# A change to a kernel

A Trainium2 kernel in Tile. Each change is traced through the code before it is run; then its result is given, and at the end why.

## The inputs

From the reference program:

~~~python
D_MODEL = 1024
BATCH = 1
SEQ = 512
DEPTH = 1
PLE_DIM = 256
RMS_EPS = 1e-6
ROPE_THETA = 10000.0
RET_HEADS = 8
RET_DK = D_MODEL // RET_HEADS
RET_DV = 2 * RET_DK
RET_CHUNK = 128
RET_QK_W = RET_HEADS * RET_DK
RET_V_W = RET_HEADS * RET_DV
NSA_HEADS = 16
NSA_GROUPS = 2
NSA_HPG = NSA_HEADS // NSA_GROUPS
NSA_DH = 64
NSA_Q_W = NSA_HEADS * NSA_DH
NSA_KV_W = NSA_GROUPS * NSA_DH
NSA_GATE_W = 3 * NSA_HEADS
CMP_LEN = 32
CMP_STRIDE = 16
CMP_HIDDEN = 256
SEL_BLOCK = 64
SEL_TOPN = 8
WINDOW = 512
NSA_QBLOCK = 64
FORCE_SCORE = 1e6
NEG_INF = -1e30
MLP_HIDDEN = 4 * D_MODEL
IN_SPLITS = [RET_QK_W, RET_QK_W, RET_V_W, RET_V_W, NSA_Q_W] + [NSA_KV_W] * 6 + [NSA_GATE_W]
D_IN = sum(IN_SPLITS)
kernel_name = "hybrid_retention_nsa_gated_block"
_drawn_inputs = setup_inputs
def setup_inputs(seed: int = 0) -> dict:
    key = jax.random.key(seed)
    ks = jax.random.split(key, 24)
    nrm = lambda k, shape, fan_in: jax.random.normal(k, shape, jnp.float32) * (fan_in ** -0.5)
    gain = lambda k, shape: 1.0 + 0.02 * jax.random.normal(k, shape, jnp.float32)
    L = DEPTH
    offs = jax.random.randint(ks[2], (BATCH, 1), 0, 1024, dtype=jnp.int32)
    return {
        "x": jax.random.normal(ks[0], (BATCH, SEQ, D_MODEL), jnp.float32),
        "p": jax.random.normal(ks[1], (DEPTH, BATCH, SEQ, PLE_DIM), jnp.float32),
        "positions": offs + jnp.arange(SEQ, dtype=jnp.int32)[None, :],
        "norm_mix_g": gain(ks[3], (L, D_MODEL)),
        "w_in": nrm(ks[4], (L, D_MODEL, D_IN), D_MODEL),
        "ret_gn_g": gain(ks[5], (L, RET_V_W)),
        "w_ret_o": nrm(ks[6], (L, RET_V_W, D_MODEL), RET_V_W),
        "cmp_pe_k": 0.1 * jax.random.normal(ks[7], (L, CMP_LEN, NSA_DH), jnp.float32),
        "cmp_k_w1": nrm(ks[8], (L, CMP_LEN * NSA_DH, CMP_HIDDEN), CMP_LEN * NSA_DH),
        "cmp_k_w2": nrm(ks[9], (L, CMP_HIDDEN, NSA_DH), CMP_HIDDEN),
        "cmp_pe_v": 0.1 * jax.random.normal(ks[10], (L, CMP_LEN, NSA_DH), jnp.float32),
        "cmp_v_w1": nrm(ks[11], (L, CMP_LEN * NSA_DH, CMP_HIDDEN), CMP_LEN * NSA_DH),
        "cmp_v_w2": nrm(ks[12], (L, CMP_HIDDEN, NSA_DH), CMP_HIDDEN),
        "w_nsa_o": nrm(ks[13], (L, NSA_Q_W, D_MODEL), NSA_Q_W),
        "w_merge_gate": nrm(ks[14], (L, D_MODEL, 2 * D_MODEL), D_MODEL),
        "w_out": nrm(ks[15], (L, D_MODEL, D_MODEL), D_MODEL),
        "norm_mlp_g": gain(ks[16], (L, D_MODEL)),
        "w_mlp_up": nrm(ks[17], (L, D_MODEL, MLP_HIDDEN), D_MODEL),
        "w_mlp_down": nrm(ks[18], (L, MLP_HIDDEN, D_MODEL), MLP_HIDDEN),
        "norm_ple_g": gain(ks[19], (L, D_MODEL)),
        "w_ple_gate": nrm(ks[20], (L, D_MODEL, D_MODEL), D_MODEL),
        "w_ple_proj": nrm(ks[21], (L, PLE_DIM, D_MODEL), PLE_DIM),
        "norm_final_g": gain(ks[22], (D_MODEL,)),
    }
def setup_inputs(seed=0):
    import zlib
    import numpy as np
    out = dict(_drawn_inputs(seed))
    spreads = {}
    factors = {'norm_mix_g': 4.362,
     'ret_gn_g': 8.0,
     'cmp_pe_k': 22.559,
     'cmp_pe_v': 30.16,
     'norm_mlp_g': 12.611,
     'norm_ple_g': 200.0,
     'norm_final_g': 22.487,
     'w_ple_gate': 21.688,
     'p': 8.0,
     'w_ple_proj': 8.0}
    for name, (base, spread) in spreads.items():
        noise = np.random.default_rng([zlib.crc32(name.encode()), seed]).standard_normal(out[name].shape)
        drawn = base * np.exp(spread * noise) if base else spread * noise
        out[name] = __import__('jax').numpy.asarray(drawn.astype(out[name].dtype))
    for name, factor in factors.items():
        out[name] = (out[name] * factor).astype(out[name].dtype)
    return out
~~~

## The kernel

This version passes the check below. Parts that the changes do not touch are left out, as marked.

~~~python
from contextlib import ExitStack
import numpy as np
import concourse.bass as bass
import concourse.tile as tile
from concourse import mybir
F32 = mybir.dt.float32
F32R = mybir.dt.float32r
I32 = mybir.dt.int32
AF = mybir.ActivationFunctionType
ALU = mybir.AluOpType
AX = mybir.AxisListType
PSUM = bass.MemoryType.PSUM
P = 128
S = 512
D = 1024
KT = D // P
NH = 8
NQ = 4
EPS = 1e-6
NEG = -1e30
GELU_C = 0.7978845608028654
MAGIC = 1.5 * 2.0**23
MAGIC_HI = 1.5 * 2.0**33
TWO_PI_1 = 6.28125
TWO_PI_2 = 0.00193500518798828125
TWO_PI_3 = 6.283185307179586 - TWO_PI_1 - TWO_PI_2
HALF_SHUFFLE = [(j + 16) % 32 for j in range(32)]
C_ID, C_CADD, C_C01 = 0, 128, 256
C_INVR, C_SGNR, C_INVN, C_SGNN = 288, 289, 291, 292
C_COLS = 294
G_MIX, G_MLP, G_PLE, G_GN = 0, 8, 16, 24
class Piece:
    def __init__(self, src, n=1024, width=512, keep=None, mark=0):
        self.src, self.n, self.width = src, n, width
# ... lines 35 to 40 stand in the diff
                w = self.n // len(self.src)
                sp.dma_start(self.raw[:, i * w : (i + 1) * w], x)
        else:
            sp.dma_start(self.raw, self.src)
    def parts(self, c0=0, c1=None):
        return [(self, i) for i in range(c0 // self.width, -(-(c1 or self.n) // self.width))] if self.width else [(self, 0)]
    def cols(self, c0, c1):
        i = c0 // self.width
        c = slice(c0 - i * self.width, c1 - i * self.width)
        return self.hi[i][:, c], self.lo[i][:, c]
class Item:
    def __init__(self, cost, pe=None, post=None, parts=(), look=None, apart=False, eager=False):
        self.cost, self.pe, self.post, self.parts = cost, pe, post, tuple(parts)
        self.apart = apart
        self.eager = eager
        self.look = (4 - len(self.parts) if self.parts else 0) if look is None else look
def weave(a, b):
    ta, tb = sum(i.cost for i in a) or 1, sum(i.cost for i in b) or 1
    out, ca, cb = [], 0.0, 0.0
    a, b = list(a), list(b)
    while a or b:
        if not b or (a and ca / ta <= cb / tb):
            ca += a[0].cost
            out.append(a.pop(0))
        else:
            cb += b[0].cost
            out.append(b.pop(0))
    return out
class Op:
    def __init__(self, eng, cost, fn, deps=(), prio=0.0, take=(), give=()):
        self.eng, self.cost, self.fn, self.deps, self.prio = eng, cost, fn, [d for d in deps if d], prio
        self.take, self.give = tuple(take), tuple(give)
        self.end = None
def arrange(ops, rings):
# ... lines 75 to 77 left out
    slot, out = {}, []
    ops = list(ops)
    while ops:
        best = None
        for i, op in enumerate(ops):
            t, ok = free[op.eng], True
            for d in op.deps:
                if d.end is None:
# ... lines 86 to 90 left out
            for tag in op.take:
                k = len(ring[tag]) - rings[tag]
                if k >= 0:
                    if ring[tag][k] is None:
# ... lines 95 to 97 left out
            if ok and (best is None or (t, op.prio) < best[:2]):
                best = t, op.prio, i
        t, _, i = best
# ... lines 101 to 112 left out
def _layer_kernel(ctx, tc, a, out):
    nc = tc.nc
    pe, act, dve, pool, sp = nc.tensor, nc.scalar, nc.vector, nc.gpsimd, nc.sync
    ctx.enter_context(tc.manual_schedule())
    open_pools = {}
    P_ = {}
    def open_(name, **kw):
        g = tc.tile_pool(name=name, reuse_waits="tile", **kw)
        P_[name] = g.__enter__()
        open_pools[name] = g
        return P_[name]
    def close(*names):
        for n in names:
            open_pools.pop(n).__exit__(None, None, None)
    const = open_("const", bufs=1)
    wp = open_("wp", bufs=2)
    sm = open_("sm", bufs=2)
    dram = open_("dram", bufs=1, space=bass.MemoryType.DRAM)
    psp = open_("psp", bufs=1, space=PSUM)
    def bank(tag, shape=(P, S)):
        return psp.tile(list(shape), F32, tag=tag, name="ps_" + tag, bufs={"s": 2, "t": 2}.get(tag, 1))
    psp.tile([P, 2 * S], F32, tag="s", name="ps_s", bufs=2)
    order, pieces_ = [], []
    deferred = []
    done, issued = set(), [0]
    def issue(p):
        if p.keep:
            if p.raw is None:
                p.raw = P_[p.keep].tile([P, p.n], F32, name=f"raw_{p.keep}_{p.mark}")
                p.load(sp)
        elif p.raw is None:
            assert pieces_[issued[0]] is p
            issued[0] += 1
            p.raw = wp.tile([P, p.n], F32, tag="raw", name="raw", bufs=3)
            p.load(sp)
    def split(n, low=True, eng=dve):
        split_part(*order[n], low, eng)
# ... lines 150 to 155 stand in the diff
            return
        issue(p)
        if not p.width:
            return
        c = slice(i * p.width, min((i + 1) * p.width, p.n))
        if i not in p.hi:
            p.hi[i] = part_tile(p, i, c, "hi")
            act.activation(p.hi[i], p.raw[:, c], AF.Copy)
        if low and i not in p.lo:
            p.lo[i] = part_tile(p, i, c, "lo")
            eng.tensor_tensor(p.lo[i], p.raw[:, c], p.hi[i].bitcast(F32), op=ALU.subtract)
            if c.stop == p.n and not p.keep:
                used(p)
    def used(p):
        done.add(p)
        while issued[0] < len(pieces_) and (issued[0] < 3 or pieces_[issued[0] - 3] in done):
            issue(pieces_[issued[0]])
    def defer(fn):
        deferred.append(fn)
    def run(items):
        for it in items:
            order.extend(it.parts)
        for p, _ in order:
            if p not in pieces_ and not p.keep:
                pieces_.append(p)
        n = 0
        for it in items:
            for _ in it.parts:
                if not it.apart:
                    split(n, eng=pool if order[n][1] in order[n][0].other else dve)
                n += 1
            if it.pe:
                it.pe()
            for p, _ in it.parts:
                if not p.width and not p.keep:
                    used(p)
            if it.post and it.eager:
                it.post()
            ahead, j = it.look, n
            while ahead and j < len(order) and (order[j][0].raw is not None or order[j][0].keep):
                ahead -= bool(order[j][0].width)
                split(j, ahead > 0, pool if order[j][1] in order[j][0].other else dve)
                j += 1
            if it.pe and it.cost > 0.25:
                for fn in [deferred.pop(0) for _ in range(len(deferred))]:
                    fn()
            if it.post and not it.eager:
                it.post()
    def mm3(ps, sh, sl, mh, ml, first, last, again=False):
        pe.matmul(ps, sh, mh, start=first, stop=False, skip_group_check=again)
        pe.matmul(ps, sh, ml, start=False, stop=False, skip_group_check=again)
        pe.matmul(ps, sl, mh, start=False, stop=last, skip_group_check=again)
    def dense(tag, pieces, xs, post, nsub=2, off=0):
        st = {}
        get, nk = xs
        mats = [(pieces[(k + off) // 8], (k + off) % 8 * P, k) for k in range(nk)]
        its, seen = [], set()
        for part in np.array_split(np.arange(nk), nsub):
            mine = [mats[i] for i in part]
            new = []
            for p, c, _ in mine:
                for q in p.parts(c, c + P):
# ... lines 218 to 220 left out
            def go(mine=mine):
# ... lines 222 to 224 left out
                for p, c, k in mine:
                    mm3(st["ps"], *p.cols(c, c + P), *x[k], k == 0, k == nk - 1)
            fin = (lambda: post(st["ps"])) if part[-1] == nk - 1 else None
            its.append(Item(0.65 * len(mine), go, fin, new))
        return its
    def rsqrt(v, n, tag, eng=dve):
# ... lines 231 to 235 left out
        def then(o, x, c, op, z):
            if eng is pool:
# ... lines 238 to 250 left out
    def parts(pool_, t, tag, name, late=False, **kw):
        hi = pool_.tile(list(t.shape), F32R, tag=tag + "h", name=name + "h", **kw)
        lo = pool_.tile(list(t.shape), F32R, tag=tag + "l", name=name + "l", **kw)
        act.activation(hi, t, AF.Copy)
        low = lambda: dve.tensor_tensor(lo, t, hi.bitcast(F32), op=ALU.subtract)
        if late:
            defer(low)
        else:
            low()
        return hi, lo
    T = {"blk": {}}
# ... lines 262 to 269 left out
    pp_dram = dram.tile([P, NQ, D], F32, name="pp_dram")
    wb, sums = {}, {}
    for name in ("w_mlp_up", "w_mlp_down"):
        wb[name] = a[name].rearrange("(q i) k (j c) -> i j q k c", i=2, j=2)
        sums[name] = {x: dram.tile([16, P, S], F32, name=f"{x}_{name}") for x in ("s1", "s2", "s3", "s4")}
    def sum_steps(chunks):
        copies, adds = [], {}
        for c, (name, q0) in enumerate(chunks):
            q = slice(q0, q0 + 2)
            w = lambda i, j: wb[name][i, j, q].rearrange("q k c -> k q c")
            t = {x: v[q].rearrange("q k c -> k q c") for x, v in sums[name].items()}
# ... lines 281 to 284 left out
    def token_rstd(accs, tag, where="t"):
        def sums():
            ps = bank(where)
            for t in range(NQ):
                for i, acc in enumerate(accs):
                    pe.matmul(ps[:, 2 * t : 2 * t + 2], T[acc][:, t * P : (t + 1) * P], ones[:, 0:2], start=i == 0, stop=i == len(accs) - 1)
            T["ss"] = ps
        def after():
            v = sm.tile([P, NQ], F32, tag=tag + "v", name="v")
            dve.tensor_scalar(v, T["ss"][:, 0 : 2 * NQ].rearrange("p (t o) -> p t o", o=2)[:, :, 0], 1.0 / D, EPS, op0=ALU.mult, op1=ALU.add)
            T[tag] = rsqrt(v, NQ, tag)
        return Item(0.3, sums, after)
    def over_partitions(tag, dst, where="t"):
        def go():
# ... lines 299 to 301 left out
        return Item(0.9, go, lambda: act.activation(dst(), T["bc"], AF.Copy))
    items = []
    add = items.append
    def tables():
        H = S // 2
        def angles():
            ang, kk, kh = T["tb"] = [*(P_["n1"].tile([P, S], F32, name=f"tb{i}") for i in range(2)), P_["nx"].tile([P, S], F32, tag="nr1", name="tb2")]
            dve.tensor_copy(kk[:, 0:H], T["pos_i"])
            for i, ci in enumerate((C_INVN, C_INVR)):
                dve.tensor_scalar_mul(ang[:, i * H : (i + 1) * H], kk[:, 0:H], cst[:, ci : ci + 1])
# ... lines 312 to 326 left out
        def ends(n, name, cs, o):
            ang, kk, _ = T["tb"]
            s_ = slice(n * H, n * H + H)
            r_ = slice(64 * o, 64 * o + 64)
            for i in range(2):
                x_ = slice(64 * i, 64 * i + 64)
                c_ = slice(H * i, H * i + H)
                act.activation(T["sin_" + name][r_, c_], ang[x_, s_], AF.Sin, scale=cst[x_, cs + o : cs + o + 1])
                act.activation(T["cos_" + name][r_, c_], kk[x_, s_], AF.Sin, bias=half_pi[x_], scale=-1.0)
# ... lines 336 to 338 left out
    def load_positions(t):
        for i in range(2):
            sp.dma_start(t[64 * i : 64 * i + 64], a["positions"][:, i * (S // 2) : (i + 1) * (S // 2)].broadcast_to([64, S // 2]))
# ... lines 342 to 345 left out
    def start():
# ... lines 347 to 362 left out
        for k in range(2):
            sp.dma_start(pT[:, k, :], a["pT"][:, k, :])
            if k == 0:
                issue(w_pp[0])
        for k in range(0, KT, 2):
            sp.dma_start(xT[:, k : k + 2, :], a["xT"][:, k : k + 2, :])
        issue(w_pp[1])
        sp.dma_start(cst, a["consts"])
        sp.dma_start(gains, a["gains"])
# ... lines 372 to 376 left out
        for k in range(2):
            T["p"].append(parts(ap, pT[:, k, :], f"p{k}", "p"))
            split_part(w_pp[0], k)
        T["acc"] = ap.tile([P, S], F32, name="acc")
# ... lines 381 to 385 left out
    def square_x(k):
        sq = T["acc"] if k == 0 else P_["a0"].tile([P, S], F32, tag="sq", name="sq", bufs=2)
        act.activation(sq, T["xT"][:, k, :], AF.Square)
        if k:
            dve.tensor_tensor(T["acc"], T["acc"], sq, op=ALU.add)
    add(Item(0, start))
    for nh in range(2):
        for t in range(NQ):
            def go(nh=nh, t=t):
# ... lines 395 to 397 left out
                for k in range(2):
                    mm3(T["pp"], T["p"][k][0][:, q], T["p"][k][1][:, q], *w.cols(k * S, (k + 1) * S), k == 0, k == 1)
            def post(nh=nh, t=t):
# ... lines 401 to 408 left out
                else:
                    act.activation(sb, T["pp"], AF.Copy, scale=0.5)
                sp.dma_start(pp_dram[:, t, nh * S : (nh + 1) * S], sb)
            early = {(0, 0): w_pp[0].parts(), (0, 2): w_pp[1].parts(), (1, 1): [(w_nv[0], 0), (w_nv[0], 1)]}
            add(Item(1.3, go, post, early.get((nh, t), ()), 0))
            if (nh, t) == (0, 3):
                bc = over_partitions("n0", lambda: T["rb"])
                add(token_rstd(("acc", "acc_b"), "n0"))
            elif (nh, t) == (1, 1):
                add(bc)
    def make_h(k):
        if k < KT:
            t = T["ht", k] = P_["a0"].tile([P, S], F32, tag="ht", name="ht", bufs=3)
            dve.scalar_tensor_tensor(t, T["xT"][:, k, :], gains[:, G_MIX + k : G_MIX + k + 1], T["rb"], op0=ALU.mult, op1=ALU.mult)
            act.activation(T["h"][k][0], t, AF.Copy)
# ... lines 424 to 427 left out
    def round_consts():
        act.activation(ident_r, ident, AF.Copy)
        act.activation(mask_r, T["mask"], AF.Copy)
    def rope_nsa(ps, scale=1.0, add=True):
# ... lines 432 to 434 left out
        dve.scalar_tensor_tensor(t1, ps, scale, T["cos_n"], op0=ALU.mult, op1=ALU.mult)
        dve.scalar_tensor_tensor(t2, t2, scale, T["sin_n"], op0=ALU.mult, op1=ALU.mult)
# ... lines 437 to 440 left out
    def post_nv():
        vcat = T["vcat"]
        for t in range(NQ):
            pv = T["nv"][t]
            vv = pv[:, 0:256].rearrange("p (r g d) -> p r g d", r=2, g=2)
            act.activation(vcat[:, :, :, t, 0:64], vv, AF.Copy)
            act.activation(gate[:, t, :], pv[:, 256:NV], AF.Tanh, scale=0.5)
            dve.tensor_tensor(vcat[:, :, :, t, 64:128], vv, vcat[:, :, :, t, 0:64].bitcast(F32), op=ALU.subtract)
        dve.tensor_scalar(gate, gate, 0.5, 0.5, op0=ALU.mult, op1=ALU.add)
    for k in range(KT):
        add(Item(0, None, lambda k=k: make_h(k + 2) if k + 2 <= KT else None))
        def go(k=k):
            if k == 0:
                T["nv"] = [bank(x, (P, NV)) for x in ("d", "v", "s", "s")]
            w = w_nv[k // 3].cols(k % 3 * NV, (k % 3 + 1) * NV)
# ... lines 456 to 458 left out
        add(Item(1.5, go, post_nv if k == KT - 1 else None, w_nv[k // 3].parts(k % 3 * NV, (k % 3 + 1) * NV) if k > 1 else (), 2))
    def cmp_start():
# ... lines 461 to 464 left out
        sp.dma_start(T["pes"], a["cmp_pe"])
        sp.dma_start(T["w2"], a["cmp_w2"])
        T["mask"] = n1.tile([P, 256], F32, tag="gl1", name="mask")
        sp.dma_start(T["mask"], a["mask"])
# ... lines 469 to 474 left out
    def load_cmp(i, c):
        p = w_cmp[i][c]
        p.raw = T["o_ret"][:, 2 * c : 2 * c + 2, :].rearrange("p a b -> p (a b)")
        sp.dma_start(p.raw, p.src)
# ... lines 479 to 490 left out
    def post_vc(ps):
        for g in range(2):
            r_ = slice(64 * g, 64 * g + 64)
            act.activation(T["dup"][1][0:64, g, :], ps[r_], AF.Copy)
            act.activation(T["dup"][1][64:128, g, 0 : S - 1], ps[r_, 1:], AF.Copy)
# ... lines 496 to 498 left out
    def take_kc(t1):
        for g in range(2):
            r_ = slice(64 * g, 64 * g + 64)
            act.activation(T["dup"][0][0:64, g, :], t1[r_], AF.Copy)
            act.activation(T["dup"][0][64:128, g, 0 : S - 1], t1[r_, 1:], AF.Copy)
    def post_key(br):
# ... lines 505 to 507 left out
        def take(t1):
            for g in range(2):
# ... lines 510 to 514 left out
                act.activation(d1[r_], src, AF.Copy)
                act.activation(d1[o_], src, AF.Copy)
# ... lines 517 to 523 left out
    def compress(i):
        w1 = w_cmp[i]
        st = {}
        its = []
        for c2 in range(2):
            def go(c2=c2):
                if c2 == 0:
                    st["pc"] = bank("st"[i])
                for c in (2 * c2, 2 * c2 + 1):
                    for j in range(4):
                        jj = 4 * c + j
                        r0 = 64 * (j % 2)
                        pe.matmul(st["pc"][r0 : r0 + 62, 0:256], T["blk"][i][:, jj, 0:62], w1[c].raw[:, j * 256 : (j + 1) * 256], start=jj < 2, stop=jj >= 14)
            def post(c2=c2):
# ... lines 538 to 543 left out
                pc = st["pcs"] = n1.tile([64, 256], F32, tag="pcs", name="pcs")
                act.activation(pc[0:62], st["pc"][64:126, 0:256], AF.Copy)
                dve.tensor_tensor(pc[0:62], pc[0:62], st["pc"][0:62, 0:256], op=ALU.add)
                pc = pc[0:62]
                sq = st["sq"] = n1.tile([64, 256], F32, tag="gl1", name="gl1")
                act.activation(sq[0:62], pc, AF.Square)
                dve.tensor_scalar(sq[0:62], sq[0:62], 0.044715, 1.0, op0=ALU.mult, op1=ALU.add)
                dve.tensor_tensor(sq[0:62], sq[0:62], pc, op=ALU.mult)
            its.append(Item(1.8, go, post, w1[2 * c2].parts() + w1[2 * c2 + 1].parts(), eager=True))
        def gelu():
            sq = st["sq"]
            gl = st["gl"] = P_["n1"].tile([64, 256], F32, tag="gl2", name="gl2")
            act.activation(sq[0:62], sq[0:62], AF.Tanh, scale=GELU_C)
# ... lines 557 to 576 left out
        def store():
            p2 = st["p2"]
            if i == 0:
                for g in range(2):
                    k1, k2 = T["kc1"][g], T["kc2"][g]
                    c = slice(31 * g, 31 * g + 31)
                    act.activation(k1[:, 0:31], p2[:, 0, c], AF.Copy, scale=0.0625)
                    dve.scalar_tensor_tensor(k2[:, 0:31], p2[:, 0, c], 0.0625, k1[:, 0:31].bitcast(F32), op0=ALU.mult, op1=ALU.subtract)
                    act.activation(k1[:, 31:32], ones[:, 0:1], AF.Copy, scale=0.0)
                    act.activation(k2[:, 31:32], ones[:, 0:1], AF.Copy, scale=0.0)
            else:
                vcmp = T["vcmp"]
                act.activation(vcmp.rearrange("p g c -> p (g c)"), cst[:, 0:256], AF.Copy, scale=0.0)
                act.activation(vcmp[0:31, :, 0:64], p2[0:31], AF.Copy, scale=0.5)
                dve.scalar_tensor_tensor(vcmp[0:31, :, 64:128], p2[0:31], 0.5, vcmp[0:31, :, 0:64].bitcast(F32), op0=ALU.mult, op1=ALU.subtract)
                act.activation(vcmp[32:64], vcmp[0:32].bitcast(F32), AF.Copy)
# ... lines 593 to 599 left out
    R = [dict() for _ in range(NH)]
    def rope_ret(h, which):
        def post(ps):
# ... lines 603 to 610 left out
            R[h][which] = parts(rw, t1, "r" + which, "r" + which, late=True)
        return post
    def head_dense(h):
        its = []
# ... lines 615 to 617 left out
        for e in range(2):
            def post_g(ps, e=e):
                th = P_["rw"].tile([P, S], F32, tag="t3", name="th")
                act.activation(th, ps, AF.Tanh, scale=0.5)
# ... lines 622 to 624 left out
        def post_v():
            vh = P_["rw"].tile([P, NQ, 256], F32R, tag="vh", name="vh")
            vl = P_["rw"].tile([P, NQ, 256], F32R, tag="vl", name="vl")
            for i in range(2):
                act.activation(vh[:, 2 * i : 2 * i + 2, :], R[h]["pv"][i], AF.Copy)
# ... lines 630 to 635 left out
        for k2 in range(4):
            def go(k2=k2):
                if k2 == 0:
                    R[h]["pv"] = [bank("d", (P, 2, 256)), bank("v", (P, 2, 256))]
                if k2 == 2:
                    R[h]["dec"] = P_["rw"].tile([P, S], F32, tag="dec", name="dec")
                    sp.dma_start(R[h]["dec"], a["decay"][h])
                for t in range(NQ):
                    q = slice(t * P, (t + 1) * P)
                    for k in (2 * k2, 2 * k2 + 1):
                        w = wv[k // 4].cols(k % 4 * 256, (k % 4 + 1) * 256)
                        mm3(R[h]["pv"][t // 2][:, t % 2, :], T["h"][k][0][:, q], T["h"][k][1][:, q], *w, k == 0 and t % 2 == 0, k == KT - 1 and t % 2 == 1)
            its.append(Item(2.6, go, post_v if k2 == 3 else None, [(wv[k2 // 2], k2 % 2)]))
# ... lines 649 to 651 left out
    def head_core(h):
        r = R[h]
        r["in"] = []
        its = []
        def inner(m2):
            def go():
                r["pi"] = [bank("t"), bank("t")]
                for i in range(2):
                    mb = 2 * m2 + i
# ... lines 661 to 663 left out
            def post():
                for i in range(2):
                    mb = 2 * m2 + i
# ... lines 667 to 669 left out
                    r["in"].append(parts(P_["rw"], t[:, :n], f"in{mb}", "in", late=True))
            return Item(0.8, go, post)
        its += [inner(0), inner(1)]
        def go():
# ... lines 674 to 691 left out
            on = r["on"] = P_["rw"].tile([P, NQ, 256], F32, tag="on", name="on")
# ... lines 693 to 696 left out
        its.append(Item(3.3, go, post))
# ... lines 698 to 702 left out
        def gated():
            r["ret"] = []
            for e in range(2):
# ... lines 706 to 710 left out
                act.activation(hi, t, AF.Copy, scale=0.5)
                defer(lambda lo=lo, hi=hi, t=t: dve.scalar_tensor_tensor(lo, t, 0.5, hi.bitcast(F32), op0=ALU.mult, op1=ALU.subtract))
                r["ret"].append((hi, lo))
        its.append(Item(0.9, turn, gated, eager=h == NH - 1))
        return its
    def ret_out(pr):
        its = []
        for n2 in range(KT // 2):
            p = Piece(a["w_ret_o"][pr, n2])
            for i in range(2):
                n = 2 * n2 + i
                def post(ps, n=n):
                    o = T["o_ret"][:, n, :]
                    if pr == 0:
                        act.activation(o, ps, AF.Copy)
# ... lines 726 to 729 left out
    def mixed(dense_items, core_items, at=(2, 4, 5, 8)):
        o, core, n = [], dict(zip(at, core_items)), 0
        for it in dense_items:
            o.append(it)
            if it.cost > 2:
# ... lines 735 to 744 left out
    items += [vc[0], tb[0], vc[1], Item(0, lambda: close("a0")), Item(0, ret_start), tb[1], v0[0], tb[2], v0[1], tb[3], v0[2], tb[4], b1[0]]
    items += [v0[3], tb[5], b1[1], Item(0, None, round_consts), kc[0], tb[6], kc[1], tb[7], ks[0], c1[0], ks[1], kw[0], c1[1], kw[1], c1[2], b0[0]]
    items += [sil0, g0[0], b0[1], g0[1], c1[3], g0[2], c0[0], g0[3], c1[4], c0[1], qk0[0], c0[2], qk0[1], c0[3], qk0[2], qk0[3], c0[4]]
# ... lines 748 to 753 left out
    def among(its, steps):
        o, n = [], 0
        for i, it in enumerate(its):
            o.append(it)
# ... lines 758 to 761 left out
    for h in range(1, NH):
        its = among(mixed(head_dense(h), head_core(h - 1)), folds_[len(folds_) * (h - 1) // 6 : len(folds_) * h // 6])
        if h == 1:
            its.append(Item(0, lambda: close("n1")))
        items += its
        if h % 2 == 0:
            items += ret_out(h // 2 - 1)
    q_cat = [None] * 4
    def q_rope(quad, pr, ps):
# ... lines 771 to 775 left out
        def hi():
            if pr == 0:
                q_cat[quad] = P_["q"].tile([P, 4, S], F32R, tag="q", name="qcat")
            for o in range(2):
                r_ = slice(64 * o, 64 * o + 64)
                act.activation(q_cat[quad][r_, 2 * pr + o, :], st["t"][r_], AF.Copy)
# ... lines 782 to 796 left out
    items += mixed(sum((q_items(i, "dvdt"[i]) for i in range(4)), []), head_core(NH - 1), (2, 3, 4, 7))
    add(Item(0, lambda: close("rw")))
    items += ret_out(3)
    def att_start():
# ... lines 801 to 806 left out
        act.activation(T["pch"][64:128], T["h"][0][0][64:128].bitcast(F32), AF.Copy, scale=0.0)
    add(Item(0, att_start))
    class Unit:
# ... lines 810 to 826 left out
        def scores(self, j):
            qc = q_cat[self.quad]
            k1, k2 = T["kc1"][self.g], T["kc2"][self.g]
            if j == 0:
                self.begin()
                if self.qt == 3:
                    self.pc = bank("t", (P, 4, 32))
                    for i in range(4):
                        pe.matmul(self.pc[:, i, :], qc[:, i, self.qs], k1[:, 0:32], start=True, stop=False)
                        pe.matmul(self.pc[:, i, :], qc[:, i, self.qs], k2[:, 0:32], start=False, stop=True)
# ... lines 837 to 847 left out
        def maxima(self, j):
# ... lines 849 to 852 left out
            elif j == 0:
                dve.tensor_tensor(self.sc, self.pc, cadd.unsqueeze(1).broadcast_to([P, 4, 32]), op=ALU.add)
# ... lines 855 to 881 left out
        def scale(self, i):
# ... lines 883 to 889 left out
        def high_c(self):
            act.activation(T["pch"][0:32], self.ptc[0:32], AF.Copy)
# ... lines 892 to 901 left out
        def high(self, i):
            hi = P_["aw"].tile([P, S], F32R, tag="pth", name="pth", bufs=2)
            act.activation(hi, self.t[i], AF.Copy)
# ... lines 905 to 915 left out
        def take_low(self):
            self.ol = P_["aw"].tile([64, S], F32, tag="ol", name="ol")
            act.activation(self.ol, self.po[64:128], AF.Copy)
# ... lines 919 to 924 left out
        def ops(self, index, q_ready, before):
# ... lines 926 to 931 left out
            cols = sum(hi - lo for lo, hi, _ in self.spans)
            tag = f"pr{qt}"
            s, mx, ex = [], [], []
            for j in range(4):
                first = j == 0
                s.append(op("pe", cols / 1200 + 0.11 + 0.85 * (first and qt == 3), lambda j=j: self.scores(j), q_ready + s[-1:],
                            take=["s"] + [tag] * first + ["t"] * (first and qt == 3)))
                mx.append(op("dve", 0.07 + self.nk / 480 + (0.1 if qt < 3 else 0.2 * first), lambda j=j: self.maxima(j), s[-1:],
                             give=[("t", s[0])] * (first and qt == 3)))
# ... lines 941 to 945 left out
            scale = [op("pool", 1.0, lambda i=i: self.scale(i), [gated]) for i in range(nb)]
# ... lines 947 to 950 left out
            first, t = last, tc_
            for i in range(nb):
                t = op("pe", 0.44, lambda i=i: self.turn(i), [scale[i], t], take=["t"], give=[(tag, s[0])] * (i == nb - 1))
# ... lines 954 to 957 left out
            op("dve", 0.67, self.take_sum, [low], give=[("ol", low), ("v", first)])
            return out, s, t
    def fill_ops(p, prio, post):
# ... lines 961 to 971 left out
        for k, it in enumerate(dense("d", [p], hs, lambda ps: st.update(ps=ps), 8)):
            i = k // 4
            last = op("pe", 0.65, it, [los[i], last], take=["d"] * (k == 0), give=[("hi", his[i]), ("lo", los[i])] * (k % 4 == 3))
            if k == 0:
                first = last
        post(op, lambda: st["ps"], last, first)
        return out
    def gate_ret(n, prio):
        o = lambda: T["o_ret"][:, n, :]
        def post(op, ps, last, first):
            th = op("act", 0.48, lambda: act.activation(ps(), ps(), AF.Tanh, scale=0.5), [last])
            op("dve", 0.66, lambda: dve.scalar_tensor_tensor(o(), ps(), 1.0, o(), op0=ALU.add, op1=ALU.mult), [th], give=[("d", first)])
        return fill_ops(Piece(a["w_merge_gate"][n]), prio, post)
    th = {}
    def gate_nsa(n, prio):
        def tanh(ps):
            th[n] = P_["th"].tile([P, S], F32, tag="th", name="th")
            act.activation(th[n], ps(), AF.Tanh, scale=0.5)
        def post(op, ps, last, first):
            op("act", 0.48, lambda: tanh(ps), [last], give=[("d", first)])
# ... lines 992 to 994 left out
    def q_fill(i, prio):
        quad, pr = i // 2, i % 2
        def post(op, ps, last, first):
            rope, both, hi, lo = q_rope(quad, pr, ps)
            r = op("dve", 2.0, rope, [last], take=["nr"], give=[("d", first)])
# ... lines 1000 to 1017 left out
    for quad, s_ in scored.items():
# ... lines 1019 to 1024 left out
    for i, op in enumerate(ops):
        if i % every == every - 1 and copies2:
            add(Item(0, copies2.pop(0)))
        if isinstance(op.fn, Item):
            op.fn.apart, op.fn.look, op.fn.cost = True, 0, 0
# ... lines 1030 to 1032 left out
        if i == len(ops) - 12:
            add(Item(0, look=2))
    assert not copies2
    adds2 = sum(adds2, [])
    merge_at = len(items)
# ... lines 1038 to 1050 left out
    def nsa_parts(quad):
        for p in range(2):
            T["nsa_p"].append(parts(P_["np"], T["nsa"][quad][:, p, :], f"n{quad}{p}", "np"))
    def gate_items(n):
        def post(ps):
            th[n] = P_["mw"].tile([P, S], F32, tag="th", name="th", bufs=3 + 2)
            act.activation(th[n], ps, AF.Tanh, scale=0.5)
        return dense(next_bank(), [Piece(a["w_merge_gate"][8 + n])], hs, post)
    def merge_items(n):
        def post_m(ps):
# ... lines 1061 to 1065 left out
            act.activation(hi, t, AF.Copy, scale=0.5)
# ... lines 1067 to 1069 left out
    for q, it in enumerate(gate_items(3) + gate_items(3 + 1)):
        items += [it, Item(0, None, lambda q=q: nsa_parts(q))]
    for n in range(KT):
        items += merge_items(n)
        if n + 3 + 2 < KT:
            items += gate_items(n + 3 + 2)
    def out_start():
# ... lines 1077 to 1086 left out
        open_("ew", bufs=2, side="right")
    add(Item(0, out_start))
    SEVEN = ("x00", "x10", "x11", "t1", "t2", "t3", "t4")
    def seventh(x, k, of="gt"):
        i = SEVEN.index(x)
        hi, lo = T[of][i // 2, k]
        c = slice(i % 2 * (S // 2), i % 2 * (S // 2) + S // 2)
        return hi[:, c], lo[:, c]
    def taken(x, k, v, sign=1.0, of="gt"):
        hi, lo = seventh(x, k, of)
        act.activation(hi, v, AF.Copy, scale=sign)
# ... lines 1098 to 1101 left out
    def combined(n, g):
        x = T["x1"][n]
        H = S // 2
        k = n % 4
        if n < 4:
            t = T["gf32"][k] = P_["gp"].tile([P, S], F32, name=f"gf{k}")
            act.activation(t, x, AF.Copy, scale=gains[:, g + n : g + n + 1])
            taken("x00", k, t[:, :H])
            def differ():
                d = T["gd", k] = P_["gp"].tile([P, H], F32, name=f"gd{k}")
                dve.tensor_tensor(d, t[:, :H], t[:, H:], op=ALU.subtract)
# ... lines 1113 to 1115 left out
        t = P_["ew"].tile([P, S], F32, tag="t1", name="gf")
        act.activation(t, x, AF.Copy, scale=gains[:, g + n : g + n + 1])
        t0, d = T["gf32"][k], T["gd", k]
        taken("x10", k, t[:, :H])
        taken("x11", k, t[:, H:])
        pool.tensor_tensor(d, d, t[:, H:], op=ALU.add)
        pool.tensor_tensor(t0[:, H:], t[:, H:], t0[:, H:], op=ALU.subtract)
        pool.tensor_tensor(t0[:, :H], d, t[:, :H], op=ALU.subtract)
        def rest():
            taken("t2", k, d, -1.0)
            taken("t3", k, t0[:, H:])
            taken("t4", k, t0[:, :H])
        defer(rest)
    def gained(n, g, acc, mlp=False):
# ... lines 1130 to 1132 left out
        else:
            hi, lo = T["gx"][n]
            gc = gains[:, g + n : g + n + 1]
            act.activation(hi, x, AF.Copy, scale=gc)
            dve.scalar_tensor_tensor(lo, x, gc, hi.bitcast(F32), op0=ALU.mult, op1=ALU.subtract)
        if n == 0:
            T[acc] = P_["ew"].tile([P, S], F32, tag="acc" if mlp else "acc2", name="acc", bufs=2 if mlp else 1)
            act.activation(T[acc], x, AF.Square)
        else:
            sq = P_["ew"].tile([P, S], F32, tag="sq" if mlp else "sq2", name="sq", bufs=2 if mlp else 1)
            act.activation(sq, x, AF.Square)
            dve.tensor_tensor(T[acc], T[acc], sq, op=ALU.add)
    for n in range(KT):
        def load_x(n=n):
            T["xs", n] = P_["ew"].tile([P, S], F32, tag="xs", name="xs")
            sp.dma_start(T["xs", n], a["xT"][:, n, :])
        def post_x(ps, n=n):
            dve.tensor_tensor(T["x1"][n], ps, T["xs", n], op=ALU.add)
            defer(lambda: gained(n, G_MLP, "acc1", True))
        add(Item(0, load_x))
        items += dense(next_bank(), [Piece(a["w_out"][n])], (lambda: ms, KT), post_x)
    H = S // 2
    class Pair:
        def __init__(self, name, q):
            self.q = q
            w, t = wb[name], sums[name]
            self.w = {"m1": w[0, 0, q], "m2": w[0, 1, q], "p4": w[1, 1, q], "p5": t["s1"][q], "p6": t["s2"][q], "p7": t["s3"][q], "p3": t["s4"][q]}
        def product(self, name, piece, col):
            ps_, x, first = {"p5": ("b", "t1", True), "m1": ("a", "x00", True), "m2": ("c", "x10", True), "p6": ("a", "t2", False), "p3": ("b", "x11", False),
                             "p7": ("a", "t3", False), "p4": ("a", "t4", False)}[name]
            def go():
                if first:
                    tag = {"a": "dv"[self.q % 2], "b": "t", "c": "s"}[ps_]
                    setattr(self, ps_, bank(tag, (P, H)))
# ... lines 1167 to 1173 stand in the diff
        def after_m1(self):
            self.s = P_["ew"].tile([P, S], F32, tag="xs", name="s12")
            act.activation(self.s[:, :H], self.a, AF.Copy)
        def after_m2(self):
            self.r0 = P_["ew"].tile([P, S], F32, tag="t1", name="r0")
            dve.tensor_tensor(self.r0[:, :H], self.c, self.s[:, :H], op=ALU.add)
        def after_p6(self):
            act.activation(self.s[:, H:], self.a, AF.Copy)
        def after_p3(self):
            dve.tensor_tensor(self.r0[:, H:], self.b, self.s[:, H:], op=ALU.add)
            self.row0()
        def after_p7(self):
            self.r1 = P_["ew"].tile([P, S], F32, tag="acc", name="r1")
            dve.tensor_tensor(self.r1[:, H:], self.a, self.s5, op=ALU.add)
            self.half1()
        def after_p4(self):
            self.row1()
    class Up(Pair):
        of = "gt"
        def row0(self):
            k, r0 = self.q % 4, self.r0
            d = self.d = P_["ew"].tile([P, H], F32, tag="hd", name="hd", bufs=3)
            if k == 0:
                hid_start()
            dve.scalar_tensor_tensor(r0, r0, 0.0, r0, op0=ALU.max, op1=ALU.mult)
            pool.tensor_tensor(d, r0[:, :H], r0[:, H:], op=ALU.subtract)
            taken("x00", k, r0[:, :H], of="ht")
            defer(lambda: taken("t1", k, d, of="ht"))
        def half1(self):
            n = self.r1[:, H:]
            dve.scalar_tensor_tensor(n, n, 0.0, n, op0=ALU.min, op1=ALU.mult)
# ... lines 1205 to 1211 stand in the diff
            pool.tensor_tensor(d2, d, r1[:, H:], op=ALU.add)
            pool.tensor_tensor(r0[:, H:], r1[:, H:], r0[:, H:], op=ALU.subtract)
            pool.tensor_tensor(r0[:, :H], d2, r1[:, :H], op=ALU.subtract)
            def rest():
                taken("t2", k, d2, -1.0, "ht")
                taken("t3", k, r0[:, H:], of="ht")
                taken("t4", k, r0[:, :H], of="ht")
            defer(rest)
    def hid_start():
        T["ht"] = {(i, k): [P_["hid"].tile([P, S if i < 3 else H], F32R, tag=f"h{x}{i}{k}", name="ht") for x in "hl"] for k in range(4) for i in range(4)}
    class Down(Pair):
        of = "ht"
        def added(self, n, r, op):
            dve.tensor_tensor(r, r, T["rb2"], op=ALU.mult)
            x = T["x1"][n]
            dve.tensor_tensor(x, x, r, op=op)
            if self.q // 4 == NQ - 1:
                defer(lambda: gained(n, G_PLE, "acc2"))
        def row0(self):
            self.added(2 * (self.q % 4), self.r0, ALU.add)
        def half1(self):
            pass
        def row1(self):
            act.activation(self.r1[:, :H], self.a, AF.Copy)
            self.added(2 * (self.q % 4) + 1, self.r1, ALU.subtract)
    def seven(kind, name, qt):
        qs = [kind(name, 4 * qt + i) for i in range(4)]
        order_ = [("p5", 0), ("m1", 0), ("p5", 1), ("m1", 1), ("m2", 0)] if kind is Up else [("m1", 0), ("p5", 0), ("m1", 1), ("p5", 1), ("m2", 0)]
        for i in range(2):
            order_ += [("p6", i)] + [("m1", i + 1)] * (i > 0) + [("p3", i), ("p7", i), ("p5", i + 2), ("m2", i + 1), ("p4", i)]
        order_ += [("p6", 2), ("m1", 3), ("p3", 2), ("m2", 3), ("p7", 2), ("p6", 3), ("p4", 2), ("p7", 3), ("p3", 3), ("p4", 3)]
        assert len(set(order_)) == len(order_) == 28
# ... lines 1244 to 1250 stand in the diff
        it = over_partitions("n1", lambda: T["rb2"], "s")
        it.post = lambda: act.activation(T["rb2"], T["bc"], AF.Square)
        return it
    def mlp_start():
        close("gp", "mp", "oret")
        fp = open_("fp", bufs=1)
        T["gf"] = fp.tile([P, D], F32, name="gf")
        T["ss2"] = fp.tile([P, NQ, 3], F32, name="ss2")
        open_("hid", bufs=1)
    def load_pp():
        xp = P_["xp"]
        free = [f"gt{x}{i}{k}" for k in (2, 3) for i in range(4) for x in "hl"]
        T["gx"] = [tuple(xp.tile([P, S], F32R, tag=f"gt{x}{i % 4}{i // 4}", name="gx") for x in "hl") for i in range(KT)]
        T["x2"] = [xp.tile([P, S], F32R, tag=free[i], name="x2t").bitcast(F32) for i in range(8)]
        T["pp8"] = [xp.tile([P, S], F32R, tag=free[8 + i], name="ppx").bitcast(F32) for i in range(8)]
        for i in range(8):
            sp.dma_start(T["pp8"][i], pp_dram[:, i // 2, i % 2 * S : i % 2 * S + S])
        sp.dma_start(T["gf"], a["norm_final_g"].broadcast_to([P, D]))
    def x2(t, c0, c1):
        i = c0 // S
        return T["x2"][2 * t + i][:, c0 - i * S : c1 - i * S]
    def pp(t, c0, c1):
# ... lines 1273 to 1278 stand in the diff
    items += seven(Up, "w_mlp_up", 1)
    items[merge_at:] = among(items[merge_at:], adds2)
    items += seven(Down, "w_mlp_down", 1)
    for qt in (2, 3):
        items += seven(Up, "w_mlp_up", qt)
# ... lines 1284 to 1289 stand in the diff
        for p in w_pg[1]:
            issue(p)
    add(Item(0, ple_start))
    def turn_x(t, f2):
        f = slice(f2 * S, (f2 + 1) * S)
        def go():
            T["xt"] = bank("t")
            for k in range(4):
                pe.transpose(T["xt"][:, k * P : (k + 1) * P], T["x1"][4 * f2 + k][:, t * P : (t + 1) * P], ident)
        return Item(0.44, go, lambda: dve.tensor_tensor(x2(t, f.start, f.stop), T["xt"], pp(t, f.start, f.stop), op=ALU.add))
    def rhalf():
        T["rh"] = sm.tile([P, NQ], F32, tag="rh", name="rh")
        dve.tensor_scalar_mul(T["rh"], T["n2"], 0.5)
    pw = {}
    def finish(t, c0, c1, ps, col, gained_=True):
        f = slice(c0, c1)
        x = lambda: x2(t, c0, c1)
        st = {}
        def gate_():
            st["th"] = P_["ew"].tile([P, S], F32, tag="t1", name="pth")
            act.activation(st["th"][:, : c1 - c0], ps(), AF.Tanh, scale=T["rh"][:, t : t + 1])
        def take():
            th = st["th"][:, : c1 - c0]
            dve.tensor_tensor(th, th, pp(t, c0, c1), op=ALU.mult)
            dve.tensor_tensor(x(), x(), th, op=ALU.add)
        def square():
            sq = P_["ew"].tile([P, S], F32, tag="sq", name="sq")
            act.activation(sq[:, : c1 - c0], x(), AF.Square, accum_out=T["ss2"][:, t, col : col + 1])
            if gained_:
                pool.tensor_tensor(x(), x(), T["gf"][:, f], op=ALU.mult)
        return gate_, take, square
    def deliver(t, cols):
        st = {}
        def factors():
            ss = T["ss2"][:, t, :]
            v = sm.tile([P, 1], F32, tag="fv", name="fv")
            dve.tensor_scalar(v, ss[:, 0:1], 1.0 / D, EPS, op0=ALU.mult, op1=ALU.add)
            for c in range(1, cols):
                dve.scalar_tensor_tensor(v, ss[:, c : c + 1], 1.0 / D, v, op0=ALU.mult, op1=ALU.add)
# ... lines 1329 to 1345 stand in the diff
        kk = k % 2
        w = w_pg[nh][k // 2].cols(kk * S + c0, kk * S + c1)
        mm3(ps[:, : c1 - c0], T["gx"][k][0][:, t * P : (t + 1) * P], T["gx"][k][1][:, t * P : (t + 1) * P], *w, k == 0, k == KT - 1)
    first = []
    for k in range(KT):
        for t in range(NQ):
            def go(k=k, t=t):
                if k == t == 0:
                    for i, x in enumerate(("d", "v", "s", "s")):
                        pw[0, i] = bank(x)
                ple(0, t, k, pw[0, t])
            first.append(Item(0.65, go, None, [(w_pg[0][k // 2], k % 2)] if t == 0 else ()))
            if k > 1 and t % 2:
                first.append(Item(0.0, None, lambda i=2 * (k - 2) + t // 2: split_part(w_pg[1][i // 2], i % 2, True, pool)) if 2 * (k - 2) + t // 2 < 8 else Item(0))
    turns = [turn_x(t, f2) for f2 in range(2) for t in range(NQ)]
    items += weave(first[:16], turns[:4])
    items += [token_rstd(("acc2",), "n2"), Item(0, None, rhalf)]
    items += weave(first[16:], turns[4:])
    behind = []
    f_ = [finish(t, 0, S, lambda t=t: pw[0, t], 0) for t in range(NQ)]
    behind.append(f_[0][0])
    for t in range(NQ):
        behind.extend([*(f_[t + 1][:1] if t + 1 < NQ else ()), *f_[t][1:]])
    banks = iter("ttdvs")
    scaled = []
    for t in range(NQ):
        for c0, c1 in ([(0, S)] if t < NQ - 1 else [(0, S // 2), (S // 2, S)]):
            for k2 in range(4):
                def go(t=t, c0=c0, c1=c1, k2=k2):
                    if k2 == 0:
                        pw[1, t, c0] = bank(next(banks))
                    for k in (2 * k2, 2 * k2 + 1):
                        ple(1, t, k, pw[1, t, c0], c0, c1)
                add(Item(1.3, go))
                for _ in range(2):
# ... lines 1381 to 1391 left out
    items += [Item(0, None, f) for f in [*behind, *scaled]]
    run(items)
    close("fw", "fp", "ew", "xp", "psp", "dram", "sm", "wp", "const")
def _tiles(w):
    k, n = w.shape
    return w.reshape(k // D, KT, P, n // P, P).transpose(0, 3, 2, 1, 4).reshape(k // D, n // P, P, KT * P)
# ... lines 1398 to 1423 left out
def layout(x, p, positions, norm_mix_g, w_in, ret_gn_g, w_ret_o, cmp_pe_k, cmp_k_w1, cmp_k_w2, cmp_pe_v, cmp_v_w1, cmp_v_w2,
# ... lines 1425 to 1427 left out
    col = np.cumsum([0, 1024, 1024, 2048, 2048, 1024] + [128] * 6 + [48])
    rq, rk, rv, rg, nq, kc, vc, ksl, vsl, kw, vw, ng = (w[:, s:e] for s, e in zip(col[:-1], col[1:]))
    perm = np.concatenate([np.arange(0, 16), np.arange(32, 48), np.arange(16, 32), np.arange(48, 64)])
    def rot(v):
        return v.reshape(D, -1, 64)[:, :, perm].reshape(D, -1)
    def cols(v):
# ... lines 1434 to 1443 left out
    return {
# ... lines 1445 to 1447 left out
        "gains": np.concatenate([cols(norm_mix_g[0]), cols(norm_mlp_g[0]), cols(norm_ple_g[0]), cols(ret_gn_g[0])], 1),
# ... lines 1449 to 1464 left out
        "w_mlp_down": _tiles(w_mlp_down[0]).reshape(NQ * KT, P, NQ, 2, P).transpose(0, 1, 3, 2, 4).reshape(NQ * KT, P, D),
        "w_ple_gate": _wide(w_ple_gate[0], S, 2),
        "norm_final_g": norm_final_g.reshape(1, D),
    }
def kernel(**inputs):
# ... lines 1470 to 1473 left out
    for name, v in layout(**{k: np.asarray(v) for k, v in inputs.items()}).items():
# ... lines 1475 to 1477 left out
    out = nc.dram_tensor("out_0_dram", (S, D), F32, kind="ExternalOutput").ap()
# ... lines 1479 to 1481 left out
    return r.results[0]["out_0_dram"].reshape(1, S, D)
~~~

## The check

Each version is built for the chip and then run in the instruction-level simulator with its race detector on. The run must end, and the outputs must be finite and agree with the reference within bounds. A version can fail by a data race, a semaphore race, a deadlock, NaN or inf, wrong values, a read of memory that it has not written, or a refusal by the build. The simulator fills memory that was never written with NaN and refuses most reads of bytes that still belong to an earlier tile. Tile gives a tile its slot at its first write; tiles of one tag take their slots in the order in which the code first writes them, while other ready work may be reordered; a deadlock over slots is found when the kernel is built.

## Change 1, to the kernel above

~~~diff
--- before.py
+++ after.py
@@ -35,6 +35,7 @@
         self.keep, self.mark = keep, mark
         self.raw, self.hi, self.lo = None, {}, {}
         self.other = ()
+        self.first = None
     def load(self, sp):
         if isinstance(self.src, list):
             for i, x in enumerate(self.src):
@@ -150,6 +151,8 @@
     def part_tile(p, i, c, tag):
         if p.keep:
             return P_[p.keep].tile([P, c.stop - c.start], F32R, name=f"{tag}_{p.keep}_{p.mark}_{i}")
+        if p.first is not None and (p.first + i) % 6 > 3:
+            return P_["ew"].tile([P, c.stop - c.start], F32R, tag=tag, name=tag, bufs=2)
         return wp.tile([P, c.stop - c.start], F32R, tag=tag, name=tag, bufs=4)
     def split_part(p, i, low=True, eng=dve):
         if not p.width and p.keep:
@@ -1167,7 +1170,7 @@
                 ps = getattr(self, ps_)
                 for k in range(4):
                     mm3(ps, *piece.cols(col + k * P, col + k * P + P), *seventh(x, k, self.of), first and k == 0, k == 3, not first)
-            return Item(1.4, go, getattr(self, "after_" + name), piece.parts(col, col + S))
+            return Item(1.4, go, getattr(self, "after_" + name), piece.parts(col, col + S), 5)
         def after_p5(self):
             self.s5 = P_["ew"].tile([P, H], F32, tag="sq", name="s5")
             act.activation(self.s5, self.b, AF.Copy)
@@ -1205,7 +1208,7 @@
             taken("x11", self.q % 4, n, of="ht")
         def row1(self):
             k, d, r0, r1 = self.q % 4, self.d, self.r0, self.r1
-            dve.tensor_copy(r1[:, :H], self.a)
+            act.activation(r1[:, :H], self.a, AF.Copy)
             dve.scalar_tensor_tensor(r1[:, :H], r1[:, :H], 0.0, r1[:, :H], op0=ALU.min, op1=ALU.mult)
             taken("x10", k, r1[:, :H], of="ht")
             d2 = P_["ew"].tile([P, H], F32, tag="hd", name="hd", bufs=3)
@@ -1244,7 +1247,8 @@
         out_ = []
         for i in range(0, 28, 2):
             pc = Piece([qs[q].w[x] for x, q in order_[i : i + 2]])
-            pc.other = {c for c in range(2) if order_[i + c][0] in ("m2",)}
+            pc.first, T["part"] = T["part"], T["part"] + 2
+            pc.other = {c for c in range(2) if order_[i + c][0] in ("m2", "p3")}
             out_ += [qs[q].product(x, pc, c * S) for c, (x, q) in enumerate(order_[i : i + 2])]
         return out_
     def over_squared():
@@ -1273,6 +1277,7 @@
         i = c0 // S
         return T["pp8"][2 * t + i][:, c0 - i * S : c1 - i * S]
     add(Item(0, mlp_start))
+    T["part"] = 0
     u0 = seven(Up, "w_mlp_up", 0)
     items += u0[:8] + [token_rstd(("acc1",), "n1", "s")] + u0[8:14] + [over_squared()] + u0[14:]
     items += seven(Down, "w_mlp_down", 0)
@@ -1284,6 +1289,8 @@
         if qt == 3:
             add(Item(0, load_pp))
         items += seven(Down, "w_mlp_down", qt)
+    for it in items[-6:]:
+        it.look = 3
     def ple_start():
         close("hid")
         open_("fw", bufs=1)
@@ -1329,17 +1336,21 @@
             st["r"] = rsqrt(v, 1, "fn")
         def scaled():
             r = st["r"]
-            o = P_["fw"].tile([P, D], F32, tag="o", name="o", bufs=4)
+            if t < 2:
+                o = P_["fw"].tile([P, D], F32, tag="o", name="o", bufs=2)
+                o0, o1 = (o[:, i * S : i * S + S] for i in range(2))
+            else:
+                o0, o1 = (P_["ew"].tile([P, S], F32, tag=("xs", "acc")[t - 2], name="o") for _ in range(2))
             rows = slice(t * P, (t + 1) * P)
-            act.activation(o[:, 0:S], x2(t, 0, S), AF.Copy, scale=r[:, 0:1])
-            (act if cols == 3 else sp).dma_start(out[rows, 0:S], o[:, 0:S])
+            act.activation(o0, x2(t, 0, S), AF.Copy, scale=r[:, 0:1])
+            (act if cols == 3 else sp).dma_start(out[rows, 0:S], o0)
             if cols == 3:
                 c = S + S // 2
-                dve.tensor_scalar_mul(o[:, S:c], x2(t, S, c), r[:, 0:1])
-                dve.scalar_tensor_tensor(o[:, c:], x2(t, c, D), r[:, 0:1], T["gf"][:, c:], op0=ALU.mult, op1=ALU.mult)
+                dve.tensor_scalar_mul(o1[:, : S // 2], x2(t, S, c), r[:, 0:1])
+                dve.scalar_tensor_tensor(o1[:, S // 2 :], x2(t, c, D), r[:, 0:1], T["gf"][:, c:], op0=ALU.mult, op1=ALU.mult)
             else:
-                dve.tensor_scalar_mul(o[:, S:], x2(t, S, D), r[:, 0:1])
-            sp.dma_start(out[rows, S:], o[:, S:])
+                dve.tensor_scalar_mul(o1, x2(t, S, D), r[:, 0:1])
+            sp.dma_start(out[rows, S:], o1)
         return factors, scaled
     w_pg = [[Piece(a["w_ple_gate"][nh, c], keep="fw" if nh else None, mark=c) for c in range(4)] for nh in range(2)]
     def ple(nh, t, k, ps, c0=0, c1=S):
~~~

### Trace

**Step 1, the hunks in order.**
- `Piece.first = None`: a new attribute.
- `part_tile`: seven-product parts with `(p.first + i) % 6 > 3` go to pool `ew`, tags `hi` and `lo`, `bufs=2`. Other parts stay in `wp`, `bufs=4`.
- `product`: `look` goes from 3 to 5.
- `Up.row1`: the copy of `self.a` from PSUM moves from Vector to Scalar.
- `seven`: `pc.first` is numbered from `T["part"]`, and the low halves of `p3` join those of `m2` on GpSimd.
- `T["part"] = 0` precedes `u0`.
- The last six products get `look = 3`.
- `scaled`: `o` has two buffers in `fw` for t<2; t=2 uses `ew` tag `xs`, and t=3 uses `ew` tag `acc`.

**Step 2, names and numbering.** Is `T["part"]` written before its first read? Its only reader is in `seven`, and the first call is `u0 = seven(Up, ...)`, on the line after `T["part"] = 0`. Each call makes 14 pieces and adds 28, and eight calls reach 224. Numbers within `seven` follow `order_`, and the item lists are appended in the same sequence, so part number k is the k-th seven part in `order`. The `among` calls wrap items, and the printed part of that function appends `it` in order.

**Step 3, slots of `hi` and `lo`.** Part numbers 0 to 3 use `wp`, 4 and 5 use `ew`, 6 to 9 use `wp`, 10 and 11 use `ew`. Part 6 takes part 0's `wp` slot, and part 10 takes part 4's `ew` slot, so reuse distance is always six. With `look=5`, item n fully splits n+1 to n+4. Part n+5 gets only `hi`, because `split(j, ahead > 0, ...)` sees zero. Can `hi` of n+5 wait for a matmul emitted later? It needs part n-1's slot, whose matmuls come from the previous item. `lo` of n+4 needs n-2's. Middle trip, item 100: `hi` of 105 (105%6=3, `wp`) follows part 99, already issued. Every slot wait points backward.

**Step 4, entering the region.** The last `w_out` item L has `look` 3, so it prepares s0, s1 and `hi` of s2, all in `wp`. The four `wp` slots then hold L, s0, s1, s2. Item s0 prepares s3, which takes L's slot after L's matmuls were issued, then s4 and `hi` of s5 in `ew`. Is `ew` open by then? `open_("ew", bufs=2, side="right")` ran in `out_start`, before the `w_out` items. Item s1 puts `hi` of s6 on s0's slot, and s0's matmuls precede it.

**Step 5, leaving the region.** The last parts are 218, 219 (`wp`), 220, 221 (`ew`), 222, 223 (`wp`). `items[-6:]` after the loop are items 218 to 223, since `load_pp` is placed before that `Down`. What would `look` 5 do here? The following `w_pg[0]` parts g0, g1, ... use only `wp`, so reuse distance falls to four there. With 3, item 221 prepares `hi` of g0 on slot 218, item 222 g1 on 219, and item 223 `hi` of g2 on 222. Each was consumed earlier. Item 217 still looks five ahead, to 222, whose slot belonged to 216. No forward wait exists.

**Step 6, raw tiles.** Does deeper lookahead outrun three raw buffers? Six parts are three pieces. The loop requires `order[j][0].raw is not None`, and `used(p)` is reached only after the last part's `lo` is emitted. `issue` takes the raw slot of a piece all of whose splits are in the program. That closes the raw ring.

**Step 7, sums in DRAM.** Raw loads of `p5`, `p6`, `p7`, `p3` read `sums`. Formerly piece m+3 was requested at item 2m-1, and now at 2m-3, two items sooner. Could it precede the add that writes those bytes? `adds2` is spread from `merge_at` to the end of `seven(Up, "w_mlp_up", 1)`, and `folds_` are placed earlier. The chunk lists and the body of `sum_steps` are left out, so the margin cannot be counted. Nothing printed shows that it is as short as two items.

**Step 8, GpSimd low halves.** For `p3` the instruction is a subtract of `p.raw` and `p.hi` into `p.lo`. All three are SBUF tiles, so the ban on GpSimd touching PSUM in the Trainium skill's PSUM page is respected. Adjacent GpSimd work includes `d`, `d2` and the `r0` subtractions, whose inputs come from posts already emitted. In item n the lookahead comes before the post, and step 3 shows its slot wait points backward, so no cycle across queues arises.

**Step 9, `Up.row1`.** `act.activation(r1[:, :H], self.a, AF.Copy)` reads fp32 PSUM and writes fp32 SBUF, legal on Scalar. `r1` was created in `after_p7`, and `order_` has p7 before p4 for each q: (p7,0) then (p4,0), (p7,1) then (p4,1), (p7,2) then (p4,2), (p7,3) then (p4,3). The next Vector op reads `r1` through a tracked tile, and the bank's next writer is ordered behind the Scalar read by Tile.

**Step 10, output tiles.** For t=2, the generator makes two [128,512] tiles of tag `xs`, two buffers; for t=3, two of tag `acc`, also two. Are old holders finished? `s12` is last read by `after_p3`, and `r1` by `Down.added`, both before the gate phase; `T["acc2"]` is tag `acc2`. With `cols == 3`, `o1[:, : S // 2]` is 256 wide like `x2(t, S, c)`, and `o1[:, S // 2 :]` matches `T["gf"][:, c:]`, 256. Columns 512 to 1023 go out through one DMA. Each tile is fully written before its DMA.

**Step 11, space.** `ew` gains 2 tags x 2 x 2048 = 8192 bytes. `fw` loses 2 x 4096 = 8192 from `o`. The final stage is unchanged: `fw` is 4 x 4096 raw plus 16 x 2048 parts plus 8192 = 57344. `hid` is 8 x (3 x 2048 + 1024) = 57344, so the MLP stage now equals the final one, where `fw` was 65536 before. For the `w_out` stage, `gp` shows 4 x 2048 + 4 x 1024 = 12288, and `o_ret` is 16384. `mp` is created in omitted lines; eight high/low pairs of that width would be 32768. The sum 61440 is below `fp` plus `fw`, 4096 + 48 + 57344 = 61488. The full total cannot be formed, but on that reading no stage exceeds the old peak.

**Step 12, weighing.** No printed line produces a fault. The riskiest new access is the six-deep split, `hi` of part n+5 over part n-1. It is closed by the period of six in `part_tile` together with `split(j, ahead > 0, ...)`, and by `it.look = 3` at the exit. The residual risks are the unseen chunk order of the DRAM sums and the unseen pool openings in `out_start`. The forecast is that the version passes.

Verdict before the run: it passes the check (chance of passing: 85 in 100).

### Result

The version passed the check.

## Why change 1 passed

A near version deadlocked:

~~~text
DeadlockException: Deadlock detected!
Tile hi_13778 (needed by I-13779, InstActivation from kernel.py::166) is waiting for a slot of tag 'hi' (without tag= or offset=, a tile's tag is its name) of pool 'wp' (bufs=4); all of that tag's slots are held by hi_13698, hi_13715, hi_13736, hi_13759.
Tile ps_v_13801 (needed by I-13818, InstMatmult from kernel.py::208) is waiting for a slot of tag 'v' of pool 'psp' (bufs=1); all of that tag's slots are held by ps_v_13598.
If the tiles on a line above must be live at the same time, raise bufs= for their tag or give some of them another tag.
  line 1488, in kernel: with tile.TileContext(nc) as tc:
~~~

From that version to this one:

~~~diff
--- before.py
+++ after.py
@@ -1290,4 +1290,6 @@
             add(Item(0, load_pp))
         items += seven(Down, "w_mlp_down", qt)
+    for it in items[-6:]:
+        it.look = 3
     def ple_start():
         close("hid")
~~~

At the exit from the last `Down`, the six-slot rotation ends: `w_pg[0]` parts g0, g1, ... all use the four `wp` slots. With `look` 5, item 223 would fully split g0 to g3 and emit `hi` of g4, which needs g0's slot. That copy sits on the Scalar queue ahead of item 223's post, because `run` emits the lookahead before a post that is not eager.

g0's slot frees only after its matmuls for all four token tiles. The one for t=1 writes `bank("v")`, still held by q=3's `self.a` ("dv"[1]). `Down.row1` frees it with `act.activation(self.r1[:, :H], self.a, AF.Copy)`, queued behind `hi` of g4. That is a cycle.

The near version's message fits: `hi_13778` finds four `wp` holders, and `ps_v_13801` waits for `ps_v_13598`. The message gives tags and source lines, not part numbers. Reading these as g4, g0 to g3, the gate's bank and q=3's bank follows from the code and from the diff, which changes only the lookahead of items 218 to 223. The sole difference is `it.look = 3` on the last six items. Item 223 then reaches only `hi` of g2, on part 222's slot, whose matmuls are already issued. The deciding rule, a ring slot plus in-order emission, comes from the code and the message. The build found the deadlock, so no program reached a chip.

The trace in hindsight. Step 6's "Six parts are three pieces" holds only from an even item: an odd item and its five parts ahead touch four pieces. The fourth piece's raw slot is still safe, because it is issued only after every split of the first piece has been emitted. Step 5 decided it: beyond the seven products the `wp` reuse distance falls to four, and `look = 3` stops item 223 at `hi` of g2; recounting slots 218, 219 and 222 agrees. It asked what `look` 5 would do but never followed it to g4 over g0 or to the `v` bank, which is the cycle. Step 7's doubt about the DRAM sums rested on left-out chunk lists, and step 11's total and step 12's `out_start` doubt on left-out allocations; the pass settles these for the build and simulator only.

To carry over. When lookahead is deepened by giving a stream extra slots, count the slots where the stream hands over to one using only the old ring, and check whether a prefetch copy stands on its engine ahead of the post that frees the PSUM bank the next consumer needs.
